# A change to a kernel

A Trainium2 kernel in Tile. Each change is traced through the code before it is run; then its result is given, and at the end why.

## The inputs

From the reference program:

~~~python
D_MODEL = 1024
BATCH = 1
SEQ = 256
DEPTH = 2
CHUNK = 64
Q_BLOCK = 128
MEM_LEN = 256
GMLP_BLOCK = 128
A_GROUPS = 4
A_CH = 128
A_WIDTH = A_GROUPS * A_CH
B_HEADS = 4
B_HEAD_DIM = 128
B_WIDTH = B_HEADS * B_HEAD_DIM
C_HEADS = 4
C_QK_DIM = 64
C_V_DIM = 2 * C_QK_DIM
C_WIDTH = C_HEADS * C_V_DIM
D_GROUPS = 8
D_WIDTH = 512
CONV_W = 3
EVEN_IN = 2 * A_WIDTH + 3 * B_WIDTH + B_HEADS
ODD_IN = 2 * (2 * C_HEADS * C_QK_DIM) + C_WIDTH + 3 * D_WIDTH
EVEN_MIX = A_WIDTH + B_WIDTH
ODD_MIX = C_WIDTH + D_WIDTH
M_HEADS = 4
M_HEAD_DIM = D_MODEL // M_HEADS
D_FF = 2816
N_EXPERTS = 8
TOP_K = 2
D_FF_EXPERT = 3584
REL_BUCKETS = 32
REL_MAX_DIST = 128
EPS = 1e-6
N_EVEN = (DEPTH + 1) // 2
N_ODD = DEPTH // 2
HEAD_DIM = 128
RET_HEADS = D_MODEL // (2 * HEAD_DIM)
RET_DK = HEAD_DIM
RET_DV = HEAD_DIM
HGRN_HEADS = D_MODEL // (2 * HEAD_DIM)
HGRN_DK = HEAD_DIM
HGRN_DV = HEAD_DIM
RET_WIDTH = RET_HEADS * RET_DV
HGRN_WIDTH = HGRN_HEADS * HGRN_DV
RET_QK_W = RET_HEADS * RET_DK
def setup_inputs(seed=0):
    out = dict(first_inputs(seed))
    for name, value in second_inputs(seed + 1).items():
        if name != "x":
            out[name + "_2"] = value
    return out
def setup_inputs(seed=0):
    import zlib
    import numpy as np
    out = dict(_drawn_inputs(seed))
    spreads = {}
    factors = {'norm_mem_q': 3.057,
     'norm_mem_kv': 3.335,
     'diff_lambda_q1': 5.048,
     'ret_norm_w_2': 8.0,
     'hgrn_norm_w_2': 8.0,
     'hgrn_lb_logits_2': 8.0,
     'norm1_w_2': 5.809,
     'norm2_w_2': 6.62,
     'ada_b_2': 3.301,
     'conv_b_2': 34.26,
     'final_norm_w_2': 7.366}
    for name, (base, spread) in spreads.items():
        noise = np.random.default_rng([zlib.crc32(name.encode()), seed]).standard_normal(out[name].shape)
        drawn = base * np.exp(spread * noise) if base else spread * noise
        out[name] = __import__('jax').numpy.asarray(drawn.astype(out[name].dtype))
    for name, factor in factors.items():
        out[name] = (out[name] * factor).astype(out[name].dtype)
    return out
~~~

## The kernel

This version passes the check below. Parts that the changes do not touch are left out, as marked.

~~~python
# ... lines 1 to 5 stand in the diff
F32 = mybir.dt.float32
F32R = mybir.dt.float32r
I32 = mybir.dt.int32
U32 = mybir.dt.uint32
U8 = mybir.dt.uint8
AF = mybir.ActivationFunctionType
ALU = mybir.AluOpType
AX = mybir.AxisListType
PSUM = bass.MemoryType.PSUM
DRAM = bass.MemoryType.DRAM
P, S, D = 128, 256, 1024
EPS = 1e-6
DFF = 2816
DFE = 3584
# ... lines 20 to 26 stand in the diff
    j, i = np.arange(P)[:, None], np.arange(P)[None, :]
    msk = [(j // (2 * m) == i // (2 * m)) & ((j // m) % 2 == 0) & ((i // m) % 2 == 1) for m in (64, 32, 16, 8, 4, 2, 1)]
    return np.ascontiguousarray(np.concatenate(msk + [j == i], 1).astype(np.uint8))
def _constants():
    i = np.arange(P)
    j2 = np.arange(S)
    parts = []
    def put(name, a):
# ... lines 35 to 37 left out
        parts.append(a)
    put("ones", np.ones((P, P)))
    put("ident", np.eye(P))
    put("tri", (i[:, None] <= j2[None, :]))
    put("stri", (i[:, None] < i[None, :]))
    put("cmask", np.where(i[None, :] <= i[:, None], 0.0, NEG))
    put("iota", np.broadcast_to(i[None, :], (P, P)))
    lev = []
    s_, t_ = i[:, None], i[None, :]
    for m in (64, 32, 16, 8, 4, 2, 1):
# ... lines 48 to 50 left out
        lev.append(np.where(right, (s_ > bd) & (s_ <= t_), (s_ > t_) & (s_ <= bd)))
# ... lines 52 to 61 left out
    rb = np.arange(512) - 255
# ... lines 63 to 76 left out
def _layout(inputs):
# ... lines 78 to 83 left out
    rows, off = [], 0
# ... lines 85 to 101 left out
    return {
        "level_masks": _LEVEL_MASKS,
        "vectors": np.ascontiguousarray(np.concatenate(cols, 1)),
        "rows": np.ascontiguousarray(np.concatenate(rows, 1)),
# ... lines 106 to 108 left out
class _Pair:
    def __init__(self, h, l):
        self.h, self.l = h, l
def block_kernel(tc, cst, *args, tap=None):
    nc = tc.nc
    V, A, T, G = nc.vector, nc.scalar, nc.tensor, nc.gpsimd
    out = args[-1]
    w = dict(zip(_ARGS, args))
    es = ExitStack()
    pp = es.enter_context(tc.tile_pool(name="persist", bufs=1))
    sp = es.enter_context(tc.tile_pool(name="small", bufs=2))
    ring = es.enter_context(tc.tile_pool(name="ring", bufs=1))
    ps = es.enter_context(tc.tile_pool(name="psum", bufs=4, space=PSUM))
    _n = [0]
    def nm(s):
        _n[0] += 1
        return f"{s}_{_n[0]}"
    def mmt(shape=(P, 512)):
# ... lines 127 to 140 stand in the diff
        np_ = nk // pieces
        for i_ in range(pieces):
            nc.sync.dma_start(raw[:, i_ * np_:(i_ + 1) * np_, :], ap[r0 + i_ * np_ * P:r0 + (i_ + 1) * np_ * P,
                                                                    c0:c0 + ncol].rearrange("(k p) n -> p k n", p=P))
        return raw
    x = pp.tile([P, 8, S], F32, name="x")
    xin = w["x_t"].rearrange("(k p) t -> p k t", p=P)
    ncore = _COLS["iota"][0] + P
    nvec, nrow = w["vectors"].shape[1], _ROWS["lam"][0] + 256
    cc = pp.tile([P, ncore], F32, name="cc")
    vt_ = pp.tile([P, nvec], F32, name="vectors")
    rw_ = pp.tile([P, nrow], F32, name="rows")
# ... lines 153 to 158 left out
    for kc in range(2):
        ahead[(("even_w_in", 0), kc * 512, 1536)] = load(("even_w_in", 0), kc * 512, 1536, pieces=2 - kc)
    nc.sync.dma_start(rw_, w["rows"][:, 0:nrow])
# ... lines 162 to 164 left out
    def con(name, pool=None, eng=None):
        o, n = _COLS[name]
        if o + n <= ncore:
            return cc[:, o:o + n]
        t = pool.tile([P, n], F32, name="c_" + name, bufs=1)
        (eng or A).dma_start(t, cst[:, o:o + n])
# ... lines 171 to 177 stand in the diff
        h = sp.tile([P, n], F32, tag="rq_h", name=nm("rqh"))
        q = sp.tile([P, n], F32, tag="rq_q", name=nm("rqq"))
        y = sp.tile([P, n], F32, tag="rq_y", name=nm("rqy"))
        b = sp.tile([P, n], I32, tag="rq_b", name=nm("rqb"))
        V.tensor_scalar(m, ss, scale, EPS, op0=ALU.mult, op1=ALU.add)
        V.tensor_scalar(b, m.bitcast(I32), 1, None, op0=ALU.logical_shift_right)
        V.tensor_scalar(y.bitcast(I32), b, -1, 0x5F3759DF, op0=ALU.mult, op1=ALU.add)
        V.tensor_scalar(h, m, -0.5, None, op0=ALU.mult)
        for _ in range(3):
            V.tensor_mul(q, y, y)
            V.tensor_mul(q, q, h)
            V.scalar_tensor_tensor(y, q, 1.5, y, op0=ALU.add, op1=ALU.mult)
        return y
    def rsqrt_cols(ss, scale):
# ... lines 192 to 194 left out
        V.tensor_scalar(m, ss, scale, EPS, op0=ALU.mult, op1=ALU.add)
        V.tensor_scalar(b, m.bitcast(I32), 1, None, op0=ALU.logical_shift_right)
        V.tensor_scalar(h, m, -0.5, None, op0=ALU.mult)
        ys = [sp.tile([P, 1], F32, tag=f"rc_y{t}", name=nm("rcy")) for t in range(2)]
        qs = [sp.tile([P, 1], F32, tag=f"rc_q{t}", name=nm("rcq")) for t in range(2)]
        for t in range(2):
            V.tensor_scalar(ys[t].bitcast(I32), b[:, t:t + 1], -1, 0x5F3759DF, op0=ALU.mult, op1=ALU.add)
        for _ in range(3):
# ... lines 203 to 209 stand in the diff
        h = pool.tile(shape, F32R, tag=tag + "h", name=nm(tag + "h"), bufs=bufs)
        l = pool.tile(shape, F32R, tag=tag + "l", name=nm(tag + "l"), bufs=bufs)
        split_into(h, l, src)
        return _Pair(h, l)
    def split_into(h, l, src):
# ... lines 215 to 231 stand in the diff
        T.matmul(o, sh, ml, start=False, stop=False)
        T.matmul(o, sl, mh, start=False, stop=stop)
    def orders(nf, nk, by_half):
        if by_half:
            return [(f, k + kk) for k in range(0, nk, 2) for f in range(nf) for kk in range(min(2, nk - k))]
        return [(f, k) for f in range(nf) for k in range(nk)]
    def fm_steps(ap, c0, X, ncol=512):
        nf = ncol // P
        banks = [mmt((P, 2, S)) for _ in range((nf + 1) // 2)]
        for kc in range(2):
            ck = chunk(ap, kc * 512, c0, ncol=ncol)
            todo = orders(nf, 4, kc == 0)
            for i, (f, k) in enumerate(todo):
# ... lines 245 to 254 left out
    def tm_steps(ap, c0, X, ncol=512):
        banks = [mmt() for _ in range(2)]
        for kc in range(2):
            ck = chunk(ap, kc * 512, c0, ncol=ncol)
            todo = orders(2, 4, kc == 0)
            for i, (t, k) in enumerate(todo):
                kk = kc * 4 + k
                wh, wl = ck(k)
                sl = slice(t * P, (t + 1) * P)
                mm3(banks[t][:, 0:ncol], X.h[:, kk, sl], X.l[:, kk, sl], wh, wl, kk == 0, kk == 7)
# ... lines 265 to 275 left out
    def proj_fm(*a, **k):
        return run(fm_steps(*a, **k))
    def proj_tm(*a, **k):
        return run(tm_steps(*a, **k))
# ... lines 280 to 286 stand in the diff
            if b == 0:
                self.acc = sq
            elif b < 3:
                V.tensor_add(self.acc, self.acc, sq)
            if b == 2:
                self.st = self.psf()
# ... lines 293 to 298 stand in the diff
            return scale
        def finish(self):
            pass
        def partial(self, sq, first):
            V.tensor_add(sq[:, 0, :], sq[:, 0, :], sq[:, 1, :])
            for t in range(2):
                T.matmul(self.st[:, t:t + 1], sq[:, 0, t * P:(t + 1) * P], ones[:, 0:1],
                         start=(first and t == 0), stop=(not first and t == 1))
        def rms(self):
            return rsqrt_cols(self.st[:, 0:2], 1.0 / D)
        def rstd(self):
            return along_free(self.rms(), self.psf)
    def along_free(r, psf):
        rb = psf()
        for t in range(2):
# ... lines 314 to 323 stand in the diff
            V.tensor_add(xs, xs, acc)
        else:
            for a in range(2):
                k = 2 * b + a
                V.scalar_tensor_tensor(x[:, k, :], acc[:, a, :], gate[:, k:k + 1], x[:, k, :],
                                       op0=ALU.mult, op1=ALU.add)
    def down(key, r0, nk, Y, y0, acc, first, last, gate=None, st=None):
        for c in range(2):
            ck = chunk(key, r0, c * 512, nk=nk)
            for f, k in orders(4, nk, not last):
                b = c * 2 + f // 2
                wh, wl = ck(k)
                mm3(acc[b][:, f % 2, :], wh[:, f * P:(f + 1) * P], wl[:, f * P:(f + 1) * P],
                    Y.h[:, y0 + k, :], Y.l[:, y0 + k, :],
                    first and k == 0 and f % 2 == 0, last and k == nk - 1 and f % 2 == 1)
                if last and k == nk - 1 and f % 2 == 1:
                    add_block(b, acc[b], gate)
                    if b > 0:
                        st.block(b - 1)
        if last:
            st.block(3)
    def outproj(key, Y, order=(0, 1), gate=None):
        acc = [mmt((P, 2, S)) for _ in range(4)]
        st = Stats(x, att)
        for i, kc in enumerate(order):
            down(key, kc * 512, 4, Y, kc * 4, acc, i == 0, i == len(order) - 1, gate, st)
        return st
    def normalise(src, Xt, scale, rb, shift=None):
        for b in range(4):
            tmp = sp.tile([P, 2, S], F32, tag="s512", name=nm("nrm"))
            for a in range(2):
                k = 2 * b + a
                V.scalar_tensor_tensor(tmp[:, a, :], src[:, k, :], scale[:, k:k + 1], rb,
                                       op0=ALU.mult, op1=ALU.mult)
            if shift is None:
                split_into(Xt.h[:, 2 * b:2 * b + 2, :], Xt.l[:, 2 * b:2 * b + 2, :], tmp)
            else:
                for a in range(2):
                    k = 2 * b + a
                    A.activation(Xt.h[:, k, :], tmp[:, a, :], AF.Identity, bias=shift[:, k:k + 1])
                    V.scalar_tensor_tensor(Xt.l[:, k, :], tmp[:, a, :], shift[:, k:k + 1], Xt.h[:, k, :],
                                           op0=ALU.add, op1=ALU.subtract)
        return Xt
    def new_X():
        return _Pair(pp.tile([P, 8, S], F32R, tag="xh", name=nm("xh")),
                     pp.tile([P, 8, S], F32R, tag="xl", name=nm("xl")))
    def ybuf(dt=F32R, shape=(P, 8, S)):
# ... lines 371 to 377 stand in the diff
        scale = st.scaled(scale)
        xu = _Pair(ybuf(F32R, (P, 8, S + 2)), ybuf(F32R, (P, 8, S + 2)))
        if shift is not None:
            A.activation(xu.h[:, :, S], shift, AF.Copy)
            V.tensor_sub(xu.h[:, :, S + 1], shift, xu.h[:, :, S])
        for k in range(8):
# ... lines 384 to 390 stand in the diff
        if shift is not None:
            bc = sp.tile([P, 4], F32, tag="lzb", name=nm("lzb"))
            A.activation(bc, rp[:, 0:4], AF.Copy)
        n = S if shift is None else S + 2
        banks = [fn() for fn in tile_fns]
        for kc in range(2):
            ck = chunk(ap, kc * 512, c0)
            for f, k in orders(4, 4, kc == 0):
                kk = kc * 4 + k
                wh, wl = ck(k)
                fs = slice(f * P, (f + 1) * P)
# ... lines 402 to 404 left out
        for f in range(4):
            if shift is not None:
                V.tensor_reduce(bc[:, f:f + 1], banks[f][:, S:S + 2], AX.X, ALU.add)
            V.tensor_mul(dst[:, f, :], banks[f][:, 0:S], rb)
            post(f, None if bc is None else bc[:, f:f + 1])
        X = normalise(st.src, new_X(), scale, rb, shift)
        st.finish()
        return X
    def ptranspose(srcs, dst):
        pt = att()
        for i, s_ in enumerate(srcs):
            T.transpose(pt[:, i * P:(i + 1) * P], s_, ident)
        return pt
    kvs = {}
    def mem_norm(l, pool, mpool, tag):
        memt = mpool.tile([P, 8, S], F32, tag=tag, name=nm("memt"))
        nc.sync.dma_start(memt, w["mem_t"].rearrange("(k p) t -> p k t", p=P))
        if l == 0:
            kvs["rb"] = pool.tile([P, S], F32, name="memr")
            A.activation(kvs["rb"], stats_of(memt, mmt).rstd(), AF.Copy)
        kvs["M"] = _Pair(pool.tile([P, 8, S], F32R, tag="mh", name=nm("mh")),
                         pool.tile([P, 8, S], F32R, tag="ml", name=nm("ml")))
        normalise(memt, kvs["M"], vec["norm_mem_kv"][:, l * 8:], kvs["rb"])
    def mem_kv(l, pool):
        M = kvs["M"]
# ... lines 430 to 441 left out
    def mem_attention(l, st, fill, after=None):
        fill(3)
        X = norm(st, vec["norm_mem_q"][:, l * 8:])
# ... lines 445 to 447 left out
        with tc.tile_pool(name=nm("ma"), bufs=2) as mp, tc.tile_pool(name=nm("mb"), bufs=1) as mq:
            for hg in range(2):
# ... lines 450 to 453 left out
                for qt in range(2):
# ... lines 455 to 460 left out
                    pr = mp.tile([P, 2, S], F32, tag="pr", name=nm("pr"))
                    softmax(lg, pr, 2)
                    pt = ptranspose([pr[:, h, m * P:(m + 1) * P] for h in range(2) for m in range(2)], None)
# ... lines 464 to 476 left out
    def softmax(lg, pr, nh, bias_fn=None):
# ... lines 478 to 480 left out
        V.tensor_reduce(mx, lg, AX.X, ALU.max, negate=True)
        if bias_fn is not None:
            mx = bias_fn(mx)
        for h in range(nh):
            A.activation(pr[:, h, :], lg[:, h, :], AF.Exp, bias=mx[:, h:h + 1], accum_out=sm[:, h:h + 1])
        V.reciprocal(rs, sm)
        n = pr.shape[-1]
        V.tensor_mul(pr, pr, rs.rearrange("p (h o) -> p h o", o=1).to_broadcast([P, nh, n]))
    def even_mixer(st, kvp):
        wi = ("even_w_in", 0)
        Yp = _Pair(None, None)
        with tc.tile_pool(name="em", bufs=1) as ep:
# ... lines 493 to 495 left out
            X = lazy_proj(st, wi, 1536, vec["norm_mix"], None, k, lambda f, bias: None,
                          (att, att, mmt, mmt))
            for i, b in enumerate(proj_fm(wi, 1024, X)):
                A.activation(q[:, 2 * i:2 * i + 2, :], b, AF.Copy, scale=128.0 ** -0.5)
            mem_norm(0, kvp, kvp, "vt")
            fs = split(row["fw"].rearrange("p (k n) -> p k n", k=8), ep, "fs")
            fb = row["fb"]
            nz = ep.tile([P, 2, 4], F32, name="nz")
            fp = att()
            for t in range(2):
# ... lines 506 to 513 stand in the diff
            A.activation(az, az, AF.Exp, scale=-1.0)
            A.activation(az, az, AF.Ln, bias=1.0)
            V.scalar_tensor_tensor(nls, nz, 0.0, az, op0=ALU.max, op1=ALU.add)
            ncq = ep.tile([P, 2, 4], F32, name="ncq")
            cqp = att()
# ... lines 519 to 522 left out
            for t, b in enumerate(proj_tm(wi, 2048, X)):
                A.activation(vv[:, t, :], b, AF.Copy)
            Yp.h, Yp.l = ybuf(), ybuf()
            for qt in range(2):
# ... lines 527 to 529 left out
                for hp in range(2):
                    lg = att((P, 2, S))
                    for hh in range(2):
# ... lines 533 to 535 left out
                        T.matmul(lg[:, hh, 0:n], nls[:, 0, h:h + 1].to_broadcast([P, P]), tri[:, 0:n], start=False,
                                 stop=(qt == 0 and hh == 1))
                        if qt == 1:
                            T.matmul(lg[:, hh, P:S], nls[:, 1, h:h + 1].to_broadcast([P, P]), tri[:, 0:P], start=False, stop=(hh == 1))
# ... lines 540 to 550 left out
                for m in range(qt + 1):
                    pt = ptranspose([sb[:, h, m * P:(m + 1) * P] for h in range(4)], None)
# ... lines 553 to 558 left out
                qs = slice(qt * P, (qt + 1) * P)
# ... lines 560 to 567 left out
            def gelu2(b, dst):
# ... lines 569 to 572 left out
                A.activation(sq, sq, AF.Tanh, scale=GELU_C)
                V.scalar_tensor_tensor(dst, sq, 1.0, b, op0=ALU.add, op1=ALU.mult)
            v2 = ep.tile([P, 2, 512], F32, name="v2")
            for t, b in enumerate(proj_tm(wi, 512, X)):
# ... lines 577 to 580 left out
                V.tensor_reduce(ss, sq.rearrange("p (g c) -> p g c", g=4), AX.X, ALU.add)
                r = rsqrt(ss, 4, 0.25 / 128.0)
                V.tensor_scalar(r, r, 0.25, None, op0=ALU.mult)
                for g in range(4):
                    gs = slice(g * P, (g + 1) * P)
                    V.scalar_tensor_tensor(v2[:, t, gs], v2[:, t, gs], r[:, g:g + 1], vg[:, gs],
                                           op0=ALU.mult, op1=ALU.mult)
            for t, b in enumerate(proj_tm(wi, 0, X)):
                u2 = ep.tile([P, 512], F32, tag="u2", name=nm("u2"))
                gelu2(b, u2)
                mx = att((P, 4, P))
                for g in range(4):
                    T.matmul(mx[:, g, :], wT[:, g, :], v2[:, t, g * P:(g + 1) * P], start=(g == 0), stop=(g == 3))
                for g in range(4):
                    V.scalar_tensor_tensor(u2[:, g * P:(g + 1) * P], mx[:, g, :], hb[:, g:g + 1],
                                           u2[:, g * P:(g + 1) * P], op0=ALU.add, op1=ALU.mult)
                pt = ptranspose([u2[:, g * P:(g + 1) * P] for g in range(4)], None)
# ... lines 598 to 604 stand in the diff
        nch = (DFF + 511) // 512
        for n in range(nch):
            n0 = n * 512
            nc_ = min(512, DFF - n0)
# ... lines 609 to 618 stand in the diff
                split_into(hid.h[:, 2 * i:2 * i + 2, :], hid.l[:, 2 * i:2 * i + 2, :], hf)
            if pend is not None:
                down(*pend, False)
            pend = (wd, n0, nf, hid, 0, acc, n == 0)
        down(*pend, True, gate, st)
        return st
    def silu2(b, _, fp):
        t = fp.tile([P, 2, S], F32, tag="th", name=nm("th"))
        A.activation(t, b, AF.Tanh, scale=0.5)
        V.scalar_tensor_tensor(t, t, 1.0, b, op0=ALU.add, op1=ALU.mult)
        return t
    def rel_bias_tiles(pool, dpool):
        bucket = con("bucket", pool)
        rb = row["rb"]
        scr = dpool.tile([P * 2048 + 512], F32, name="scr")
        for h in range(4):
            b = att()
            T.matmul(b, rb[:, h:h + 1].to_broadcast([P, P]), bucket, start=True, stop=True)
# ... lines 637 to 655 left out
    def heads_to_features(o, Yp, h0, t, gain):
        pt = ptranspose([o[:, h, :] for h in range(4)], None)
        for h in range(4):
            src = pt[:, h * P:(h + 1) * P]
# ... lines 660 to 662 left out
    def odd_mixer(st, scr, fill):
        wi = ("odd_w_in", 0)
        fill(3)
        X = norm(st, vec["norm_mix"][:, 8:])
        fill(1)
        Yp = _Pair(None, None)
        with tc.tile_pool(name="om", bufs=1) as ep:
# ... lines 670 to 695 left out
            for qt in range(2):
                n = (qt + 1) * P
                o = att((P, 4, P))
                for hp in range(2):
                    hs = slice(hp * 2, hp * 2 + 2)
                    prs, rss = [], []
                    for mp in range(2):
                        pr = ep.tile([P, 2, S], F32, tag=f"pr{mp}", name=nm("pr"))
# ... lines 704 to 725 left out
                    pt = ptranspose([prs[0][:, hh, m * P:(m + 1) * P] for m in range(qt + 1) for hh in range(2)], None)
# ... lines 727 to 742 left out
            for i, b in enumerate(proj_fm(wi, 2048, X)):
                yc = ep.tile([P, 2, S], F32, tag="yc", name=nm("yc"))
                for a in range(2):
                    f = 2 * i + a
                    V.tensor_scalar(yc[:, a, :], hs[:, f, :], cw[:, 8 + f:9 + f], None, op0=ALU.mult)
                    for j in (1, 0):
                        d = 2 - j
                        V.scalar_tensor_tensor(yc[:, a, d:S], hs[:, f, 0:S - d], cw[:, j * 4 + f:j * 4 + f + 1],
                                               yc[:, a, d:S], op0=ALU.mult, op1=ALU.add)
# ... lines 752 to 755 left out
    def moe(st):
        with tc.tile_pool(name="moe", bufs=1) as ep:
            xg = ep.tile([P, 8, S], F32, tag="GT", name="xg")
            scale = vec["norm_ffn"][:, 8:]
            for kk in range(8):
                A.activation(xg[:, kk, :], x[:, kk, :], AF.Copy, scale=scale[:, kk:kk + 1])
            r = st.rms()
            rwt = row["rw"].rearrange("p (k n) -> p k n", k=8)
            lp = att()
            for kk in range(8):
                T.matmul(lp[0:NE, 0:S], rwt[:, kk, :], xg[:, kk, :], start=(kk == 0), stop=(kk == 7))
            lgT = ep.tile([NE, S], F32, name="lgT")
            V.tensor_copy(lgT, lp[0:NE, 0:S])
            lt = att()
            for t in range(2):
                T.transpose(lt[:, t * NE:(t + 1) * NE], lgT[:, t * P:(t + 1) * P], ident[0:NE, 0:NE])
            lg = ep.tile([P, 2, NE], F32, name="lg")
# ... lines 773 to 786 stand in the diff
            for t in range(2):
                V.max(top[:, t, :], lg[:, t, :])
                V.max_index(idx[:, t, :], top[:, t, :], lg[:, t, :])
# ... lines 790 to 805 stand in the diff
            most = ep.tile([P, 1], F32, name="most")
            mosti = ep.tile([P, 1], I32, name="mosti")
            V.tensor_reduce(most, cq[:, 0:NE], AX.X, ALU.max)
# ... lines 809 to 814 stand in the diff
            A.activation(ge[:, :, 1], ge[:, :, 1], AF.Exp)
            V.tensor_scalar(ge[:, :, 0], ge[:, :, 1], 1.0, None, op0=ALU.add)
            V.reciprocal(ge[:, :, 0], ge[:, :, 0])
            V.tensor_mul(ge[:, :, 1], ge[:, :, 1], ge[:, :, 0])
            for t in range(2):
                V.tensor_scalar(C[:, t, :], sel[:, t, 0, :], ge[:, t, 0:1], None, op0=ALU.mult)
                V.scalar_tensor_tensor(C[:, t, :], sel[:, t, 1, :], ge[:, t, 1:2], C[:, t, :],
                                       op0=ALU.mult, op1=ALU.add)
            state = {}
            def places(base):
                state["Gm"] = ep.tile([P, 2, NE, P], F32R, tag="Gm", name=nm("Gm"))
                state["GT"] = ep.tile([P, NE, S], F32R, tag="GT", name=nm("GT"))
                state["gs"] = ep.tile([P, NE], F32, tag="gs", name=nm("gs"))
                state["pos"] = pos
                if base:
                    state["pos"] = ep.tile([P, 2, NE], F32, name="pos2")
                    V.tensor_scalar(state["pos"], pos, float(base), None, op0=ALU.subtract)
            def gather(pr):
                Gm, GT, ps_ = state["Gm"], state["GT"], state["pos"]
                for e in (2 * pr, 2 * pr + 1):
# ... lines 835 to 841 stand in the diff
                    for a in range(2):
                        kk = 2 * kp + a
                        for t in range(2):
                            for i, src in enumerate((xp.h, xp.l)):
                                T.matmul(b[:, a, :], src[:, t, kk * P:(kk + 1) * P],
                                         Gm[:, t, 2 * pr:2 * pr + 2, :],
                                         start=(a == 0 and t == 0 and i == 0), stop=(a == 1 and t == 1 and i == 1))
                    split_into(H.h[:, 2 * kp:2 * kp + 2, :], H.l[:, 2 * kp:2 * kp + 2, :], b)
                pt = ptranspose([Gm[:, t, 2 * pr + i, :].bitcast(F32) for i in range(2) for t in range(2)], None)
                A.activation(GT[:, 2 * pr:2 * pr + 2, :], pt.rearrange("p (i t) -> p i t", i=2), AF.Copy)
                gb = att()
                for i in range(2):
                    e = 2 * pr + i
                    for t in range(2):
                        T.matmul(gb[:, i:i + 1], Gm[:, t, e, :].bitcast(F32), C[:, t, e:e + 1],
                                 start=(i == 0 and t == 0), stop=(i == 1 and t == 1))
                V.tensor_copy(state["gs"][:, 2 * pr:2 * pr + 2], gb[:, 0:2])
                return H
            def expert_proj(ap, c0, H, sl):
                b = mmt()
                for kc in range(2):
                    ck = chunk(ap, kc * 512, c0)
# ... lines 864 to 868 left out
            def expert_down(e, n, hid, acc):
                last = n == DFE // 512 - 1
# ... lines 871 to 875 left out
                if last:
                    yt = ybuf(F32R, (P, 2, D))
                    GT, gs = state["GT"], state["gs"][:, e:e + 1]
                    for c in range(2):
                        cs = slice(c * 512, (c + 1) * 512)
                        A.activation(yt[:, 0, cs], acc[c], AF.Copy, scale=gs)
                        V.scalar_tensor_tensor(yt[:, 1, cs], acc[c], gs, yt[:, 0, cs], op0=ALU.mult, op1=ALU.subtract)
                    for b in range(4):
                        o = mmt((P, 2, S))
                        for a in range(2):
                            ds = slice((2 * b + a) * P, (2 * b + a + 1) * P)
# ... lines 887 to 889 left out
            def round_(base):
                places(base)
                pend = None
                H = gather(0)
                for e in range(NE):
                    acc = [att() for _ in range(2)]
                    sl = slice((e % 2) * P, (e % 2 + 1) * P)
                    He = H
                    for n in range(DFE // 512):
                        gb = expert_proj(("moe_w_gate", 0, e), n * 512, He, sl)
                        th = ep.tile([P, 512], F32, tag="th", name=nm("th"), bufs=2)
                        A.activation(th, gb, AF.Tanh, scale=0.5)
                        V.scalar_tensor_tensor(th, th, 1.0, gb, op0=ALU.add, op1=ALU.mult)
                        ub = expert_proj(("moe_w_up", 0, e), n * 512, He, sl)
                        V.scalar_tensor_tensor(th, th, 0.5, ub, op0=ALU.mult, op1=ALU.mult)
                        pt = ptranspose([th[:, f * P:(f + 1) * P] for f in range(4)], None)
                        hid = split(pt.rearrange("p (f s) -> p f s", f=4), ep, "hid", bufs=2)
# ... lines 907 to 923 stand in the diff
            acc = sp.tile([P, 512], F32, tag="adaa", name=nm("adaa"), bufs=1)
            for kc in range(2):
                raw = load(("ada_w_2", l), kc * 512, n * 512)
                for k in range(4):
                    kk = kc * 4 + k
                    if kk == 0:
                        V.tensor_scalar(acc, raw[:, k, :], cact[:, kk:kk + 1], None, op0=ALU.mult)
                    else:
                        V.scalar_tensor_tensor(acc, raw[:, k, :], cact[:, kk:kk + 1], acc, op0=ALU.mult, op1=ALU.add)
# ... lines 933 to 935 left out
            for f in range(4):
                T.matmul(cb[:, f:f + 1], acc[:, f * P:(f + 1) * P], ones[:, 0:1], start=(f == 0), stop=(f == 3))
            V.tensor_add(cols[:, n * 4:n * 4 + 4], cb[:, 0:4], vec["ada_b_2"][:, l * 48 + n * 4:l * 48 + n * 4 + 4])
            yield
    def modulation(cols, nvec, base):
        sc = sp.tile([P, 8], F32, tag="modsc", name=nm("modsc"))
        V.scalar_tensor_tensor(sc, cols[:, base + 8:base + 16], 1.0, nvec[:, 0:8], op0=ALU.add, op1=ALU.mult)
        return sc, cols[:, base:base + 8]
    def hybrid_mixer(l, st, cols, lb, omlb, levr, lmask, cpool):
        wi = ("w_in_2", l)
        sc, sh = modulation(cols, vec["norm1_w_2"][:, l * 8:], 0)
        Yp = _Pair(None, None)
        with tc.tile_pool(name="hm", bufs=1) as ep:
# ... lines 949 to 969 left out
            for t in range(2):
                pt = ptranspose([lft[:, h, t * P:(t + 1) * P] for h in range(4)], None)
# ... lines 972 to 1036 left out
            for c0, scale in ((0, 1.0), (512, 128.0 ** -0.5)):
                dst = ep.tile([P, 4, S], F32, name=nm("rot"), tag="hk" if c0 else "hq")
                for i, b in enumerate(proj_fm(wi, c0, X)):
# ... lines 1040 to 1045 left out
                    cs = rc.rearrange("p (o n) -> p o n", o=1).to_broadcast([P, 2, S])
# ... lines 1047 to 1085 left out
    def conv_silu2(l):
        cw, cb = vec["conv_w_2"][:, l * 66:], vec["conv_b_2"][:, l * 22:]
        def act(b, f0, fp):
            nf = 2
            a = fp.tile([P, 2, S], F32, tag="ca", name=nm("ca"))
            for i in range(nf):
                f = f0 + i
                V.tensor_scalar(a[:, i, :], b[:, i, :], cw[:, 44 + f:45 + f], cb[:, f:f + 1], op0=ALU.mult, op1=ALU.add)
                for j in (1, 0):
                    d = 2 - j
                    V.scalar_tensor_tensor(a[:, i, d:S], b[:, i, 0:S - d], cw[:, j * 22 + f:j * 22 + f + 1],
                                           a[:, i, d:S], op0=ALU.mult, op1=ALU.add)
            t = fp.tile([P, 2, S], F32, tag="th", name=nm("th"))
            A.activation(t, a, AF.Tanh, scale=0.5)
            V.scalar_tensor_tensor(t, t, 1.0, a, op0=ALU.add, op1=ALU.mult)
            return t
        return act
    def filler(gens):
        gens = list(gens)
        def fill(n):
            while n > 0 and gens:
# ... lines 1107 to 1109 left out
                except StopIteration:
                    gens.pop(0)
        return fill
    adac = [pp.tile([P, 48], F32, name=f"adac{l}") for l in range(2)]
    cact = pp.tile([P, 8], F32, name="cact")
    A.activation(cact, vec["c_2"][:, 0:8], AF.Tanh, scale=0.5)
# ... lines 1116 to 1122 stand in the diff
        if tap: tap("mix0", x)
        st = mem_attention(0, st, filler([mem_kv(0, kvp)]), lambda pool: mem_norm(1, kvp, pool, "memt"))
        if tap: tap("mem0", x)
        fill = filler([mem_kv(1, kvp)])
        with tc.tile_pool(name="ff0", bufs=2) as fp:
            fill(3)
            X = norm(st, vec["norm_ffn"])
            scr = rel_bias_tiles(fp, dpool)
            fill(1)
            st = ffn(X, ("ffn_w_gate", 0), ("ffn_w_up", 0), ("ffn_w_down", 0), silu2, fp)
        if tap: tap("ffn0", x)
        st = odd_mixer(st, scr, fill)
        if tap: tap("mix1", x)
        st = mem_attention(1, st, fill)
        if tap: tap("mem1", x)
    side[0](999)
    side[0] = None
    moe(st)
    if tap: tap("ffn1", x)
    def final_norm(st, name, after):
        rb = st.rstd()
        for b in range(4):
            for k in (2 * b, 2 * b + 1):
                V.scalar_tensor_tensor(x[:, k, :], x[:, k, :], vec[name][:, k:k + 1], rb, op0=ALU.mult, op1=ALU.mult)
            after(b)
    class ChainedStats(Stats):
        def __init__(self, g, pool):
            self.g, self.src, self.psf = g, x, mmt
# ... lines 1151 to 1156 stand in the diff
                A.activation(sq, x[:, 2 * b:2 * b + 2, :], AF.Square)
                for a in range(2):
                    for t in range(2):
                        T.matmul(self.st[:, 2 * t:2 * t + 2], sq[:, a, t * P:(t + 1) * P], g2[:, 2 * b + a, :],
                                 start=(b + a + t == 0), stop=(b == 3 and a == 1 and t == 1))
        def close(self):
# ... lines 1163 to 1167 left out
            r2 = rsqrt_cols(m, 1.0 / D)
            rr = [sp.tile([P, 1], F32, tag=f"cs_r{t}", name=nm("csr")) for t in range(2)]
            for t in range(2):
                V.tensor_mul(rr[t], r[t], r2[t])
            rb = along_free(rr, mmt)
            self.rb = along_free(r, mmt)
            return rb
        def rstd(self):
            return self.close()
        def scaled(self, scale):
            sc = sp.tile([P, 8], F32, tag="cs_s", name=nm("css"))
            V.tensor_mul(sc, scale[:, 0:8], self.g[:, 0:8])
# ... lines 1180 to 1183 left out
    with tc.tile_pool(name="b2", bufs=1) as bp:
        st = ChainedStats(vec["norm_final"], bp)
# ... lines 1186 to 1201 left out
        V.tensor_scalar(omlb, lb, -1.0, 1.0, op0=ALU.mult, op1=ALU.add)
# ... lines 1203 to 1208 left out
        for l in range(2):
            st = hybrid_mixer(l, st, adac[l], lb, omlb, levr, lmask, cpool)
            if tap: tap(f"hyb{l}", x)
            with tc.tile_pool(name=nm("cf"), bufs=2) as fp:
                sc, sh = modulation(adac[l], vec["norm2_w_2"][:, l * 8:], 24)
                zt = fp.tile([P, 4, S], F32, name=nm("zt"), bufs=1)
                X = lazy_proj(st, ("w_gate_2", l), 0, sc, sh, zt,
# ... lines 1216 to 1222 stand in the diff
    es.close()
_LARGE = ['even_w_in', 'even_w_out', 'odd_w_in', 'odd_w_out', 'mem_w_q', 'mem_w_kv', 'mem_w_o', 'ffn_w_gate',
          'ffn_w_up', 'ffn_w_down', 'moe_w_gate', 'moe_w_up', 'moe_w_down', 'w_in_2', 'w_out_2', 'ada_w_2',
          'w_gate_2', 'w_val_2', 'w_down_2']
_LAID = ['level_masks', 'vectors', 'rows', 'x_t', 'mem_t']
_ARGS = _LAID + _LARGE
def kernel(**inputs):
    import numpy as _np
    import concourse.bacc as _bacc
    import concourse.tile as _tile
    from concourse import mybir as _mybir
    from concourse.bass_utils import run_bass_kernel_spmd as _run
# ... lines 1235 to 1240 left out
    args = [nc.dram_tensor(n, a.shape, _mybir.dt.from_np(a.dtype), kind="ExternalInput").ap()
            for n, a in arrays.items()]
    args.append(nc.dram_tensor("out_0_dram", (D, S), F32, kind="ExternalOutput").ap())
# ... lines 1244 to 1248 left out
~~~

## The check

Each version is built for the chip and then run in the instruction-level simulator with its race detector on. The run must end, and the outputs must be finite and agree with the reference within bounds. A version can fail by a data race, a semaphore race, a deadlock, NaN or inf, wrong values, a read of memory that it has not written, or a refusal by the build. The simulator fills memory that was never written with NaN and refuses most reads of bytes that still belong to an earlier tile. Tile gives a tile its slot at its first write; tiles of one tag take their slots in the order in which the code first writes them, while other ready work may be reordered; a deadlock over slots is found when the kernel is built.

## Change 1, to the kernel above

~~~diff
--- before.py
+++ after.py
@@ -1,5 +1,5 @@
 import math
-from contextlib import ExitStack
+from contextlib import ExitStack, nullcontext
 import numpy as np
 import concourse.bass as bass
 from concourse import mybir
@@ -20,7 +20,6 @@
 NE = 8
 NEG = -1.0e30
 LAM_INIT = 0.8 - 0.6 * math.exp(-0.3)
-LOW = 0
 GELU_C = math.sqrt(2.0 / math.pi)
 _COLS = {}
 def _level_masks():
@@ -127,14 +126,17 @@
         return ps.tile(list(shape), F32, tag="mm", name=nm("mm"))
     def att(shape=(P, 512)):
         return ps.tile(list(shape), F32, tag="at", name=nm("at"))
-    rings = [(ring, 5, 4, True)]
+    spare = [None]
     side = [None, 0]
     ahead = {}
-    def load(key, r0, c0, nk=4, ncol=512, pieces=1):
-        if rings[-1][3] and (key, r0, c0) in ahead:
+    split_ahead = {}
+    pin = [None, 0, None]
+    def load(key, r0, c0, nk=4, ncol=512, pieces=1, raw=None):
+        if spare[0] is None and (key, r0, c0) in ahead:
             return ahead.pop((key, r0, c0))
-        pool, nraw, _, _ = rings[-1]
-        raw = pool.tile([P, nk, ncol], F32, tag="raw", name=nm("raw"), bufs=nraw)
+        if raw is None:
+            pool, nraw = (ring, 5) if spare[0] is None else (spare[0], 1)
+            raw = pool.tile([P, nk, ncol], F32, tag="raw", name=nm("raw"), bufs=nraw)
         ap = w[key[0]]
         for i_ in key[1:]:
             ap = ap[i_]
@@ -171,7 +173,7 @@
         return t
     def rows(name, t, eng=None):
         o, n = _ROWS[name]
-        (eng or A).dma_start(t, w["rows"][:, o:o + n])
+        (eng or nc.sync).dma_start(t, w["rows"][:, o:o + n])
     ident, tri, stri, cmask, iota, ones = (con(k) for k in ("ident", "tri", "stri", "cmask", "iota", "ones"))
     def rsqrt(ss, n, scale):
         m = sp.tile([P, n], F32, tag="rq_m", name=nm("rqm"))
@@ -203,7 +205,8 @@
             for t in range(2):
                 V.scalar_tensor_tensor(qs[t], ys[t], h[:, t:t + 1], ys[t], op0=ALU.mult, op1=ALU.mult)
             for t in range(2):
-                V.scalar_tensor_tensor(ys[t], qs[t], 1.5, ys[t], op0=ALU.add, op1=ALU.mult)
+                last = V.scalar_tensor_tensor(ys[t], qs[t], 1.5, ys[t], op0=ALU.add, op1=ALU.mult)
+        pin[0], pin[2] = last, nc.cur_bb
         return ys
     def split(src, pool, tag, shape=None, bufs=None):
         shape = list(shape or src.shape)
@@ -215,17 +218,25 @@
         A.activation(h, src, AF.Copy)
         V.tensor_sub(l, src, h)
     def chunk(key, r0, c0, nk=4, ncol=512):
+        if spare[0] is not None:
+            def one(k):
+                p_ = split(load(key, r0 + k * P, c0, 1, ncol), spare[0], "w", bufs=1)
+                return p_.h[:, 0, :], p_.l[:, 0, :]
+            return one
+        if (key, r0, c0) in split_ahead:
+            return split_ahead.pop((key, r0, c0))
         parts = []
-        step = rings[-1][2]
-        for k0 in range(0, nk, step):
-            raw = load(key, r0 + k0 * P, c0, min(step, nk - k0), ncol)
-            for j in range(0, min(step, nk - k0), 2):
+        raw = load(key, r0, c0, nk, ncol)
+        held = pin[0] is not None and pin[1] <= 0 and pin[2] is nc.cur_bb
+        hold = tc.issue_after(pin[0].ins) if held else nullcontext()
+        pin[1] -= 1
+        with hold:
+            for j in range(0, nk, 2):
                 parts.append(split(raw[:, j:j + 2, :], ring, "w", bufs=5))
         if side[0] is not None:
             side[1] += 1
             if side[1] % 2 == 0:
-                with tc.high_priority(offset=-LOW):
-                    side[0](1)
+                side[0](1)
         return lambda k: (parts[k // 2].h[:, k % 2, :], parts[k // 2].l[:, k % 2, :])
     def mm3(o, sh, sl, mh, ml, start, stop):
         T.matmul(o, sh, mh, start=start, stop=False)
@@ -280,7 +291,11 @@
     class Stats:
         def __init__(self, src, psf):
             self.src, self.psf = src, psf
-            self.acc = None
+            self.acc, self.done = None, False
+        def all(self):
+            for b in range(4):
+                self.block(b)
+            return self
         def block(self, b):
             sq = sp.tile([P, 2, S], F32, tag="sq", name=nm("sq"), bufs=3)
             self.square(sq, b)
@@ -293,6 +308,7 @@
                 self.partial(self.acc, True)
             elif b == 3:
                 self.partial(sq, False)
+                self.done = True
         def square(self, sq, b):
             A.activation(sq, self.src[:, 2 * b:2 * b + 2, :], AF.Square)
         def scaled(self, scale):
@@ -314,10 +330,7 @@
             T.matmul(rb[:, t * P:(t + 1) * P], r[t].to_broadcast([P, P]), ident, start=(t == 0), stop=(t == 1))
         return rb[:, 0:S]
     def stats_of(src, psf=None):
-        st = Stats(src, psf or att)
-        for b in range(4):
-            st.block(b)
-        return st
+        return Stats(src, psf or att).all()
     def add_block(b, acc, gate=None):
         xs = x[:, 2 * b:2 * b + 2, :]
         if gate is None:
@@ -371,7 +384,9 @@
         return pp.tile(list(shape), dt, tag="y", name=nm("y"), bufs=2)
     def norm(st, scale, shift=None):
         scale = st.scaled(scale)
-        X = normalise(st.src, new_X(), scale, st.rstd(), shift)
+        rb = st.rstd()
+        pin[1] = 1
+        X = normalise(st.src, new_X(), scale, rb, shift)
         st.finish()
         return X
     def lazy_proj(st, ap, c0, scale, shift, dst, post, tile_fns):
@@ -384,7 +399,10 @@
             A.activation(xu.h[:, k, 0:S], st.src[:, k, :], AF.Copy, scale=scale[:, k:k + 1])
             V.scalar_tensor_tensor(xu.l[:, k, 0:S], st.src[:, k, :], scale[:, k:k + 1], xu.h[:, k, 0:S],
                                    op0=ALU.mult, op1=ALU.subtract)
+        if not st.done:
+            st.all()
         rp = st.rstd()
+        pin[1] = 2
         rb = sp.tile([P, S], F32, tag="lzr", name=nm("lzr"), bufs=1)
         A.activation(rb, rp, AF.Copy)
         bc = None
@@ -506,8 +524,10 @@
                 for kk in range(8):
                     mm3(fp[:, t * 4:t * 4 + 4], X.h[:, kk, t * P:(t + 1) * P], X.l[:, kk, t * P:(t + 1) * P],
                         fs.h[:, kk, :], fs.l[:, kk, :], t == 0 and kk == 0, t == 1 and kk == 7)
-            for t in range(2):
-                V.scalar_tensor_tensor(nz[:, t, :], fp[:, t * 4:t * 4 + 4], -1.0, fb, op0=ALU.mult, op1=ALU.subtract)
+            with tc.issue_after(pin[0].ins):
+                for t in range(2):
+                    V.scalar_tensor_tensor(nz[:, t, :], fp[:, t * 4:t * 4 + 4], -1.0, fb, op0=ALU.mult,
+                                           op1=ALU.subtract)
             az = ep.tile([P, 2, 4], F32, name="az")
             nls = ep.tile([P, 2, 4], F32, name="nls")
             V.scalar_tensor_tensor(az, nz, -1.0, nz, op0=ALU.mult, op1=ALU.max)
@@ -598,7 +618,7 @@
                 split_into(Yp.h[:, 0:4, t * P:(t + 1) * P], Yp.l[:, 0:4, t * P:(t + 1) * P],
                            pt.rearrange("p (g q) -> p g q", g=4))
         return outproj(("even_w_out", 0), Yp, order=(1, 0))
-    def ffn(X, wg, wu, wd, act, fp, gate=None, gb=None):
+    def ffn(X, wg, wu, wd, act, fp, gate=None, gb0=None):
         acc = [att((P, 2, S)) for _ in range(4)]
         st = Stats(x, mmt)
         pend = None
@@ -609,10 +629,12 @@
             nf = nc_ // P
             hid = _Pair(fp.tile([P, 4, S], F32R, tag="hh", name=nm("hh")),
                         fp.tile([P, 4, S], F32R, tag="hl", name=nm("hl")))
-            if n > 0 or gb is None:
+            if n > 0 or not gb0:
                 gb = proj_fm(wg, n0, X, ncol=nc_)
-            g2 = [act(b, n * 4 + 2 * i, fp) for i, b in enumerate(gb)]
+                g2 = [act(b, n * 4 + 2 * i, fp) for i, b in enumerate(gb)]
             ub = proj_fm(wu, n0, X, ncol=nc_)
+            if n == 0 and gb0:
+                g2 = [act(b, 2 * i, fp) for i, b in enumerate(gb0)]
             for i, b in enumerate(ub):
                 hf = fp.tile([P, 2, S], F32, tag="hf", name=nm("hf"))
                 V.scalar_tensor_tensor(hf, g2[i], 0.5, b, op0=ALU.mult, op1=ALU.mult)
@@ -773,14 +795,13 @@
             for t in range(2):
                 V.tensor_scalar(lg[:, t, :], lt[:, t * NE:(t + 1) * NE], r[t], None, op0=ALU.mult)
             xp = _Pair(ybuf(F32R, (P, 2, D)), ep.tile([P, 2, D], F32R, name="xsl"))
+            pts = []
             for t in range(2):
                 for c in range(2):
-                    cs = slice(c * 512, (c + 1) * 512)
                     pt = mmt()
                     for k in range(4):
                         T.transpose(pt[:, k * P:(k + 1) * P], xg[:, c * 4 + k, t * P:(t + 1) * P], ident)
-                    A.activation(xp.h[:, t, cs], pt, AF.Copy, scale=r[t])
-                    V.scalar_tensor_tensor(xp.l[:, t, cs], pt, r[t], xp.h[:, t, cs], op0=ALU.mult, op1=ALU.subtract)
+                    pts.append((t, slice(c * 512, (c + 1) * 512), pt))
             top = ep.tile([P, 2, 8], F32, name="top")
             idx = ep.tile([P, 2, 8], U32, name="idx")
             idf = ep.tile([P, 2, 2], F32, name="idf")
@@ -790,16 +811,10 @@
             V.tensor_copy(idf, idx[:, :, 0:2])
             sel = ep.tile([P, 2, 2, NE], F32, name="sel")
             M = ep.tile([P, 2, NE], F32, name="M")
-            for t in range(2):
-                for j in range(2):
-                    V.tensor_scalar(sel[:, t, j, :], iota[:, 0:NE], idf[:, t, j:j + 1], None, op0=ALU.is_equal)
-                V.tensor_add(M[:, t, :], sel[:, t, 0, :], sel[:, t, 1, :])
-            pq = att()
-            T.matmul(pq[:, 0:NE], stri, M[:, 0, :], start=True, stop=False)
-            T.matmul(pq[:, NE:2 * NE], ones, M[:, 0, :], start=False, stop=False)
-            T.matmul(pq[:, NE:2 * NE], stri, M[:, 1, :], start=False, stop=True)
-            pos = ep.tile([P, 2, NE], F32, name="pos")
-            V.tensor_copy(pos, pq[:, 0:2 * NE].rearrange("p (t e) -> p t e", t=2))
+            for j in range(2):
+                V.tensor_tensor(sel[:, :, j, :], iota[:, 0:NE].rearrange("p (o n) -> p o n", o=1).to_broadcast([P, 2, NE]),
+                                idf[:, :, j:j + 1].to_broadcast([P, 2, NE]), op=ALU.is_equal)
+            V.tensor_add(M, sel[:, :, 0, :], sel[:, :, 1, :])
             cq = att()
             T.matmul(cq[:, 0:NE], ones, M[:, 0, :], start=True, stop=False)
             T.matmul(cq[:, 0:NE], ones, M[:, 1, :], start=False, stop=True)
@@ -809,6 +824,15 @@
             V.tensor_copy(mosti, most)
             load_most = nc.values_load(mosti[0:1, 0:1], min_val=0, max_val=S,
                                        skip_runtime_bounds_check_because="a count of at most 256 tokens")
+            pq = att()
+            T.matmul(pq[:, 0:NE], stri, M[:, 0, :], start=True, stop=False)
+            T.matmul(pq[:, NE:2 * NE], ones, M[:, 0, :], start=False, stop=False)
+            T.matmul(pq[:, NE:2 * NE], stri, M[:, 1, :], start=False, stop=True)
+            pos = ep.tile([P, 2, NE], F32, name="pos")
+            V.tensor_copy(pos, pq[:, 0:2 * NE].rearrange("p (t e) -> p t e", t=2))
+            for t, cs, pt in pts:
+                A.activation(xp.h[:, t, cs], pt, AF.Copy, scale=r[t])
+                V.scalar_tensor_tensor(xp.l[:, t, cs], pt, r[t], xp.h[:, t, cs], op0=ALU.mult, op1=ALU.subtract)
             ge = ep.tile([P, 2, 2], F32, name="ge")
             C = ep.tile([P, 2, NE], F32, name="C")
             V.tensor_sub(ge[:, :, 1], top[:, :, 1], top[:, :, 0])
@@ -835,7 +859,7 @@
                     for t in range(2):
                         V.tensor_scalar(Gm[:, t, e, :], iota, ps_[:, t, e:e + 1], M[:, t, e:e + 1],
                                         op0=ALU.is_equal, op1=ALU.mult)
-                H = new_X() if pr % 2 else _Pair(ep.tile([P, 8, S], F32R, tag="Hh", name=nm("Hh")),
+                H = new_X() if pr % 2 and spare[0] is None else _Pair(ep.tile([P, 8, S], F32R, tag="Hh", name=nm("Hh")),
                                                  ep.tile([P, 8, S], F32R, tag="Hl", name=nm("Hl")))
                 for kp in range(4):
                     b = att((P, 2, S))
@@ -907,17 +931,23 @@
                         if pend is not None:
                             expert_down(*pend)
                         pend = (e, n, hid, acc)
-                        if e % 2 == 1 and n == 3 and e < NE - 1:
+                        if e % 2 == 1 and n == (3 if spare[0] is None else DFE // 512 - 1) and e < NE - 1:
                             H = gather(e // 2 + 1)
                 expert_down(*pend)
             wg0, wu0 = ("moe_w_gate", 0, 0), ("moe_w_up", 0, 0)
-            for key, r0, c0 in ((wg0, 0, 0), (wg0, 512, 0), (wu0, 0, 0), (wu0, 512, 0), (wg0, 0, 512)):
-                ahead[(key, r0, c0)] = load(key, r0, c0)
+            for r0 in (0, 512):
+                split_ahead[(wg0, r0, 0)] = chunk(wg0, r0, 0)
+            held = {(wu0, 512, 0): "xh", (wg0, 512, 512): "xl"}
+            for key, r0, c0 in ((wu0, 0, 0), (wu0, 512, 0), (wg0, 0, 512), (wg0, 512, 512), (wu0, 0, 512),
+                                (wu0, 512, 512), (("moe_w_down", 0, 0), 0, 0)):
+                tag = held.get((key, r0, c0))
+                raw = pp.tile([P, 4, 512], F32, tag=tag, name=nm("held")) if tag else None
+                ahead[(key, r0, c0)] = load(key, r0, c0, raw=raw)
             with tc.If(load_most > P):
                 with tc.tile_pool(name="ring2", bufs=1) as r2:
-                    rings.append((r2, 1, 2, False))
+                    spare[0] = r2
                     round_(P)
-                    rings.pop()
+                    spare[0] = None
             round_(0)
     def ada(l, cact, cols):
         for n in range(12):
@@ -1116,7 +1146,7 @@
     V.scalar_tensor_tensor(cact, cact, 1.0, vec["c_2"][:, 0:8], op0=ALU.add, op1=ALU.mult)
     V.tensor_scalar(cact, cact, 0.5, None, op0=ALU.mult)
     side[0] = filler([ada(l, cact, adac[l]) for l in range(2)])
-    st = stats_of(x)
+    st = Stats(x, att)
     dpool = es.enter_context(tc.tile_pool(name="dscr", bufs=1, space=DRAM))
     with tc.tile_pool(name="kvp", bufs=1) as kvp:
         st = even_mixer(st, kvp)
@@ -1151,6 +1181,7 @@
             g2 = pool.tile([P, 8, 2], F32, name="cs_g")
             G.memset(g2, 1.0)
             V.tensor_mul(g2[:, :, 1], g[:, 0:8], g[:, 0:8])
+            self.done = True
             self.st = mmt()
             for b in range(4):
                 sq = sp.tile([P, 2, S], F32, tag="sq", name=nm("sq"), bufs=3)
@@ -1216,7 +1247,7 @@
                               lambda f, bias: A.activation(zt[:, f, :], zt[:, f, :], AF.Identity, bias=bias),
                               (att, att, mmt, mmt))
                 st = ffn(X, ("w_gate_2", l), ("w_val_2", l), ("w_down_2", l), conv_silu2(l), fp,
-                         gate=adac[l][:, 40:48], gb=[zt[:, 0:2, :], zt[:, 2:4, :]])
+                         gate=adac[l][:, 40:48], gb0=[zt[:, 0:2, :], zt[:, 2:4, :]])
             if tap: tap(f"cffn{l}", x)
     od = out.rearrange("(k p) t -> p k t", p=P)
     final_norm(st, "final_norm_w_2", lambda b: nc.sync.dma_start(od[:, 2 * b:2 * b + 2, :], x[:, 2 * b:2 * b + 2, :]))
~~~

### Trace

1. The diff, in order.
   - Imports gain `nullcontext`, and `LOW` goes.
   - `rings` becomes `spare`; `split_ahead` and `pin` are new; `load` takes an optional `raw`.
   - `rows` defaults to the sync queue.
   - `rsqrt_cols` records `last` and `nc.cur_bb`.
   - `chunk` gains a one-k path in `spare[0]` (tags `raw`, `w`, bufs=1), a `split_ahead` pop, and `issue_after`.
   - `Stats` gains `done` and `all`; `norm` and `lazy_proj` set `pin[1]`, and `lazy_proj` may run `st.all()`.
   - The `nz` operations are put behind `pin[0]`.
   - `ffn` delays the first `act` when `gb0` is given.
   - `moe`: four `mm` banks in `pts` are drained later, `sel`/`M` are vectorised, `cq` moves before `pq`, and `H` and the gather point depend on `spare`. Prefetch grows to two split chunks and seven loads, two of them in tags `xh`/`xl`.
   - `ChainedStats` sets `done`; the first `st` is an unfilled `Stats`.

2. Are the first statistics ever missing? `st = Stats(x, att)` reaches `lazy_proj` in `even_mixer`. There `if not st.done: st.all()` runs blocks 0 to 3: block 0 sets `acc`, block 2 takes the bank and runs `partial(self.acc, True)`, block 3 runs `partial(sq, False)`. Only then does `st.rstd()` read `self.st`. Nothing printed writes `x` between. For outproj and ffn, `down(..., last)` ends in `st.block(3)`, so `done` is True and nothing is accumulated twice. `ChainedStats` bypasses the base constructor but assigns `self.done = True` itself, so the attribute exists.

3. Can the `issue_after` edges form a cycle? `pin[0]` is always an instruction already traced, and the held instructions are later ones on the vector queue: `V.tensor_sub` in `split_into`, and the `nz` operations. `last` depends on statistics traced earlier. A held split delays the release of a `raw` slot, but nothing before `last` in the code needs that slot. Edges therefore point forward in code order. After `norm`, `pin[1]` = 1: the first chunk is free and leaves 0, the second is held. In `lazy_proj`, its own two chunks are free. `side[0](1)` is outside `with hold`.

4. Does an edge cross a block boundary? `pin[2] is nc.cur_bb` is tested in `chunk`. The `nz` block has no such test, but `mem_norm(0, ...)` just before it calls `rstd`, so its `pin[0]` is recent, and no control flow is printed between. Inside `tc.If`, `chunk` returns through the `spare` path before the test.

5. The `spare` path, round_(P). `one(k)` loads `[P,1,512]` at `r0 + k*P` and splits into `wh`/`wl` with one slot each. `ck(k)` is called per k, where printed; the expert loops' bodies are left out. With one fetch per matmul group the slot is released by the three matmuls of `mm3` before the next split. Per partition the pool holds 2048 + 2048 + 2048 bytes, against the former `raw` of 4096: growth of 2 KiB. The total cannot be formed from the printed lines.

6. `H` in round_(P): tag `Hh` has one slot, so can gather(1) wait on itself? It now runs at e=1, n = 3584//512 - 1 = 6, after both `expert_proj` calls of that n with `He`. All reads of the old `H` precede it; `expert_down` reads `hid`. In round_(0), gather(1) is at n=3 and takes `xh`/`xl`, while e=1 still reads `Hh`: separate slots.

7. The held tiles. `xh` holds [P,4,512] fp32 = 8192 bytes, as does [P,8,256]. The earlier X of `mem_attention` is finished by code order. Readers: (wu0,512,0) at e=0 n=0, (wg0,512,512) at e=0 n=1. The next `new_X` is gather(1) at e=1, after both. In the If the condition `pr % 2 and spare[0] is None` keeps `new_X` out, so no new tile of tags `xh`/`xl` is asked for while the prefetched ones are held; `load` and `chunk` also leave `ahead` and `split_ahead` unpopped there.

8. Slots of `raw` (5): two loads for `split_ahead`, then (wu0,0,0), (wg0,0,512), (wu0,0,512), (wu0,512,512), moe_w_down: seven. The first two are released by their splits, traced before the others, so five remain. `w` (5): four pairs stay held. In round_(0) gate pops both chunks, its eight matmul groups release them, and the up projection's first split has one free slot, the next ones the released slots. Then (wu0,0,0), held, (wg0,0,512), held, (wu0,0,512), (wu0,512,512) are popped before any later `raw` load must wait. No wait cycle.

9. PSUM. `pts` holds all four `mm` slots; from there to the drains only `att` tiles (`cq`, `pq`) are asked for. `st` came from `outproj` with `att`, so `st.st` is not an `mm` slot. The drains come before `round_`. `pq`'s start=True matmul is followed by writes at disjoint columns with start=False; the Trainium skill's page on PSUM says a clear bit makes these overwrite, and the second pair accumulates on columns NE:2NE as intended. The `r[t]` tiles are not recycled: no `rsqrt_cols` runs between.

10. The vectorised routing. `sel[:, :, j, :]` is [P,2,8]; `iota` is broadcast with o=1 to [P,2,8]; `idf[:, :, j:j+1]` is repeated 8 times along the last axis. Element (t,e) is `iota[e] == idf[t,j]`, the former values. `M` sums j = 0 and 1. All operands are fp32 SBUF on VectorE starting at partition 0, so no quadrants differ. `mosti` is written before `values_load`; `pos` is written before `places` reads it.

11. `ffn` with `gb0`: n=0 skips `proj_fm(wg)`, computes `ub`, then `act(b, 2*i, fp)`, so f0 = 0 and 2, equal to `n*4 + 2*i` at n=0. `zt` was written by `post`. At n ≥ 1, and without `gb0`, `g2` is assigned in the first branch. `ub` holds two `mm` banks while `act` reads SBUF.

12. `rows` on the sync queue: the write is still a tracked DMA into `t`, and the Tile dependency covers its readers. No printed line still names `LOW` or `rings`.

13. Weighing. No wrong index, missing writer or wait cycle emerged. The riskiest new access is the prefetch into `xh`/`xl` held over the conditional; it is closed by `new_X() if pr % 2 and spare[0] is None` and by the `spare` tests in `load` and `chunk`. Remaining doubt lies in 2 KiB more in the conditional pool, whose total is not visible, and in single-slot `w` with unseen expert loops. The forecast is that it passes.

Verdict before the run: it passes the check (chance of passing: 82 in 100).

### Result

The version passed the check.

## Why change 1 passed

A near version deadlocked:

~~~text
DeadlockException: Deadlock detected!
Tile Hh_1931_9981 (needed by I-9992, InstActivation from kernel.py::218) is waiting for a slot of tag 'Hh' of pool 'moe' (bufs=1); all of that tag's slots are held by Hh_1080_7417.
Tile at_1935_10005 (needed by I-10006, InstMatmult from kernel.py::869) is waiting for a slot of tag 'at' of pool 'psum' (bufs=4); all of that tag's slots are held by at_1612_9022, at_1613_9023, at_1933_9983, at_1934_9994.
Tile raw_2077_10447 (needed by I-10448, InstDMACopy from kernel.py::145) is waiting for a slot of tag 'raw' of pool 'ring2' (bufs=1); all of that tag's slots are held by raw_2074_10438.
[cut]
~~~

From that version to this one:

~~~diff
--- before.py
+++ after.py
@@ -131,5 +131,5 @@
     ahead = {}
     split_ahead = {}
-    pin = [None, 0]
+    pin = [None, 0, None]
     def load(key, r0, c0, nk=4, ncol=512, pieces=1, raw=None):
         if spare[0] is None and (key, r0, c0) in ahead:
@@ -207,5 +207,5 @@
             for t in range(2):
                 last = V.scalar_tensor_tensor(ys[t], qs[t], 1.5, ys[t], op0=ALU.add, op1=ALU.mult)
-        pin[0] = last
+        pin[0], pin[2] = last, nc.cur_bb
         return ys
     def split(src, pool, tag, shape=None, bufs=None):
@@ -228,5 +228,6 @@
         parts = []
         raw = load(key, r0, c0, nk, ncol)
-        hold = tc.issue_after(pin[0].ins) if pin[0] is not None and pin[1] <= 0 else nullcontext()
+        held = pin[0] is not None and pin[1] <= 0 and pin[2] is nc.cur_bb
+        hold = tc.issue_after(pin[0].ins) if held else nullcontext()
         pin[1] -= 1
         with hold:
@@ -931,5 +932,5 @@
                             expert_down(*pend)
                         pend = (e, n, hid, acc)
-                        if e % 2 == 1 and n == 3 and e < NE - 1:
+                        if e % 2 == 1 and n == (3 if spare[0] is None else DFE // 512 - 1) and e < NE - 1:
                             H = gather(e // 2 + 1)
                 expert_down(*pend)
~~~

The riskiest place is the expert input `H` of the conditional `round_(P)`. `new_X() if pr % 2 and spare[0] is None` makes every `H` there use tag `Hh`, which has one slot. The deciding code is `n == (3 if spare[0] is None else DFE // 512 - 1)`: in that round `gather` waits until n = 3584 // 512 - 1 = 6, after both `expert_proj` calls that read the old `H`. What is left, `expert_down`, reads `hid`.

The near version gathers at n == 3, while n = 4 to 6 must still read the old tile. Its message shows this: `Hh_1931_9981` waits at I-9992 on `Hh_1080_7417`. Line 218 is `A.activation(h, src, AF.Copy)`, the split inside `gather`. Two of the four `at` slots, `at_1933` and `at_1934`, are likely gather's `b` tiles, waiting for that split; the other two are likely the experts' accumulators. Later `at` tiles and the one-slot `raw` of `ring2` queue behind, so the reads that would free `Hh_1080` likely never come: a cycle.

The rule, from the code and the message, is that the next tile of a one-slot tag waits until the old one has been read for the last time, so those reads must not depend on that write or on work that queues behind it. In `round_(0)`, n = 3 is safe because `H` alternates between `xh`/`xl` and `Hh`. The other changed lines concern `pin`; `chunk` returns on the `spare` path before them.

On a chip. No chip run of this version is shown, and a pass in the simulator leaves that open.

The trace in hindsight. The forecast was right. Step 6 decided it: it asked whether `Hh` with one slot waits on itself and closed it with n = 6, the line the near version lacks. Recounted: n = 6, 6144 bytes against 4096, five remaining `raw` loads, four held `w` pairs, 8192 bytes in `xh`. Step 13 ranked the `xh`/`xl` prefetch as riskiest, whereas the near failure sat in `Hh`. Step 9 leans on left-out lines for `st` coming from `outproj`; steps 5 and 6 on those of `expert_proj` and `expert_down`. The pass settles the build doubts of step 13, pool space and single-slot `w`.

To carry over. When an early prefetch writes a tile of a one-slot tag inside a special path, check that the last read of the previous tile stands before it in the code on that path, not just on the usual one where the buffers alternate.
